# A change to a kernel

A Trainium2 kernel in Tile. Each change is traced through the code before it is run; then its result is given, and at the end why.

## The inputs

From the reference program:

~~~python
D_MODEL = 1024
BATCH = 1
SEQ = 1024
DEPTH = 1
MEM_LEN = 256
D_MIX = D_MODEL
GM_WIDTH = D_MIX // 2
CHUNK = 128
GM_HEAD_DIM = 128
GM_HEADS = GM_WIDTH // GM_HEAD_DIM
SSM_WIDTH = D_MIX // 4
SSM_GROUP = 16
SSM_GROUPS = SSM_WIDTH // SSM_GROUP
SSM_STATE = 64
XA_WIDTH = D_MIX - GM_WIDTH - SSM_WIDTH
XA_HEADS = 4
XA_HEAD_DIM = XA_WIDTH // XA_HEADS
IN_WIDTH = 3 * GM_WIDTH + 2 * SSM_WIDTH + 2 * XA_WIDTH
SPLITS = (GM_WIDTH, 2 * GM_WIDTH, 3 * GM_WIDTH,
          3 * GM_WIDTH + SSM_WIDTH, 3 * GM_WIDTH + 2 * SSM_WIDTH,
          3 * GM_WIDTH + 2 * SSM_WIDTH + XA_WIDTH)
DN_ALPHA = (2 * DEPTH) ** 0.25
DN_BETA = (8 * DEPTH) ** -0.25
LN_EPS = 1e-5
DT_MIN = 0.001
DT_MAX = 0.1
_first_inputs = first_inputs
_narrow_inputs = first_inputs
HEAD_DIM = 64
HG_HEADS = 4
HG_KEY = 64
HG_VAL = 64
SB_HEADS = 6
FOX_HEADS = 6
HG_KW = HG_HEADS * HG_KEY
HG_WIDTH = HG_HEADS * HG_VAL
SB_WIDTH = SB_HEADS * HEAD_DIM
FOX_WIDTH = FOX_HEADS * HEAD_DIM
HG_CHUNK = 64
def setup_inputs(seed=0):
    out = dict(first_inputs(seed))
    for name, value in second_inputs(seed + 1).items():
        if name != "x":
            out[name + "_2"] = value
    for name, value in third_inputs(seed + 2).items():
        if name != "x":
            out[name + "_3"] = value
    return out
def setup_inputs(seed=0):
    import zlib
    import numpy as np
    out = dict(_drawn_inputs(seed))
    spreads = {}
    factors = {}
    for name, (base, spread) in spreads.items():
        noise = np.random.default_rng([zlib.crc32(name.encode()), seed]).standard_normal(out[name].shape)
        drawn = base * np.exp(spread * noise) if base else spread * noise
        out[name] = __import__('jax').numpy.asarray(drawn.astype(out[name].dtype))
    for name, factor in factors.items():
        out[name] = (out[name] * factor).astype(out[name].dtype)
    return out
~~~

## The kernel

This version passes the check below. Parts that the changes do not touch are left out, as marked.

~~~python
import itertools
import math
from contextlib import ExitStack, contextmanager
import numpy as np
import concourse.bass as bass
import concourse.tile as tile
from concourse import act_sets, mybir
F32 = mybir.dt.float32
F32R = mybir.dt.float32r
BF16 = mybir.dt.bfloat16
AF = mybir.ActivationFunctionType
ALU = mybir.AluOpType
# ... lines 13 to 15 left out
P = 128
T = 1024
D = 1024
KT = 8
HF = 512
# ... lines 21 to 28 left out
def layout(i):
# ... lines 30 to 61 left out
    w2 = i["w_in_2"][0]
# ... lines 63 to 69 left out
    a["w_ff_2"] = wfm(np.concatenate([w2[:, 3328:], np.zeros((D, P - 6), np.float32)], axis=1))[0]
    kp = lambda w, g: c(w.reshape(KT // g, g, P, -1).transpose(0, 2, 1, 3)).reshape(KT // g, P, -1)
    a["w_hi"] = kp(w2[:, 512:768], 4)
    a["w_out_2"] = wfm(i["w_out_2"][0])
    a["w_ff1"] = wfm(i["w_ff1_2"][0])
    a["w_ff2"] = c(i["w_ff2_2"][0])
# ... lines 76 to 85 left out
    w3 = i["w_in_3"][0]
    put("norm_mix_g", cols(i["norm_mix_g_3"]))
    put("norm_ffn_g", cols(i["norm_ffn_g_3"]))
    put("ple_g", cols(i["ple_norm_g_3"]))
    put("final_g", cols(i["final_norm_g_3"]))
    put("q_g", cols(i["q_norm_g_3"]))
    put("kv_g", cols(i["kv_norm_g_3"]))
    for j in range(3):
        put(f"cw{j}", cols(i["conv_w_3"][0, j]))
        put(f"fw{j}", cols(i["ffn_conv_w_3"][0, j]))
    put("fcb", cols(i["ffn_conv_b_3"]))
    rot = (np.arange(32) + 16) % 32
    kr = w3[:, 1920:]
    a["w_in_3"] = wfm(np.concatenate([w3[:, :1920], kr, kr[:, rot], kr, kr[:, rot]], axis=1))
# ... lines 100 to 125 left out
def wfm(w):
    k, n = w.shape
    return np.ascontiguousarray(w.reshape(k // P, P, n // P, P).transpose(2, 1, 0, 3)).reshape(n // P, P, k)
def cols(v):
# ... lines 130 to 137 left out
class Norm:
    def __init__(self, row):
        self.xs = [[None, None] for _ in range(KT)]
        self.ms, self.cols = [None, None], [None, None]
        self.rst = OnUse(lambda hf: row(self.cols[hf]))
class Kern:
    def __init__(self, ctx, tc, d):
        self.tc, self.nc, self.d = tc, tc.nc, d
        nc = self.nc
        self.sb = ctx.enter_context(tc.tile_pool(name="sb", bufs=1))
        self.dr = ctx.enter_context(tc.tile_pool(name="dr", bufs=1, space=DRAM))
        self.ctx = ctx
        self.pools = {}
        self.wb = ctx.enter_context(tc.tile_pool(name="wb", bufs=3))
        self.pb = ctx.enter_context(tc.tile_pool(name="pb", bufs=1, space=PSUM))
        self.wturn = self.turn = 0
        self.bufs = {"X": 16, "S": 32}
        self.pools["S"] = ctx.enter_context(tc.tile_pool(name="sp", bufs=1))
        cn = self.sb.tile([P, len(CONSTS), P], F32, tag="cn", name="cn")
        for i, n in enumerate(CONSTS):
            setattr(self, n, cn[:, i, :])
        self.cn2 = cn[:, 0:2, :].rearrange("p n f -> p (n f)")
        vc = self.sb.tile([P, d["vecs"].shape[1]], F32, tag="vc", name="vc")
        self.cn, self.vc = cn, vc
        self.epsc = {}
        self.idb, self.cau, self.strict = (self.sb.tile([P, P], BF16, name=n) for n in ("idb", "cau", "strict"))
        for m, op in ((self.cau, ALU.is_ge), (self.strict, ALU.is_gt)):
            nc.gpsimd.memset(m, 0.0)
            nc.gpsimd.affine_select(m, m, [[-1, P]], op, NEG, base=0, channel_multiplier=1)
        self.nhalf = self.sb.tile([P, 8], F32, name="nhalf")
# ... lines 168 to 174 stand in the diff
        nc.sync.dma_start(self.cn, d["consts"].rearrange("p (n f) -> p n f", f=P))
        nc.sync.dma_start(self.vc, d["vecs"])
        nc.vector.tensor_copy(self.idb, self.ident)
    def v(self, name, i=0):
        o = VECS[name][0] + i
        return self.vc[:, o:o + 1]
    def vs(self, name):
# ... lines 182 to 189 left out
    def h(self, name, tag="G", dt=F32, shape=(P, HF)):
        return self.pools.get(tag, self.sb).tile(list(shape), dt, tag=tag, bufs=self.bufs[tag], name=name)
    def small(self, name, shape, dt=F32, bufs=2):
        return self.sb.tile(list(shape), dt, tag=f"s_{name}", bufs=bufs, name=name)
    @contextmanager
    def phase(self, name, nw=0, accs=LINEAR, side="left", **banks):
        with ExitStack() as cx:
            self.nw = nw
            if nw:
                self.wx = cx.enter_context(self.tc.tile_pool(name="w" + name, bufs=nw, side=side))
            self.px = cx.enter_context(self.tc.tile_pool(name="p" + name, bufs=1, space=PSUM))
            self.banks = banks
            self.accs = accs
            yield
    def pt(self, tag, shape=(P, HF)):
        pool, banks = (self.pb, BASE) if tag in BASE else (self.px, self.banks)
        return pool.tile(list(shape), F32, tag=tag, bufs=banks[tag], name="ps_" + tag)
    def acc(self):
        self.turn += 1
        return self.pt(self.accs[self.turn % len(self.accs)])
    def load_ln_exp(self, after=None):
        with ExitStack() as cx:
            if after is not None:
                cx.enter_context(self.tc.issue_after(after.ins))
            self.table = self.nc.scalar.add_instruction(mybir.InstLoadActFuncSet(name=self.nc.get_next_instruction_name(), act_func_set_id=LN_EXP_SET))
    def ln(self, out, x, **kw):
        if self.table is None:
# ... lines 217 to 219 left out
    def load_w(self, src, n=1024):
        nc = self.nc
        self.wturn += 1
        pool = self.wb if self.wturn % (3 + self.nw) < 3 else self.wx
        raw = self.wb.tile([P, KT * P], F32, tag="WR", bufs=2, name="wr")
        hi = pool.tile([P, KT * P], F32R, tag="WH", name="wh")
        lo = pool.tile([P, KT * P], F32R, tag="WL", name="wl")
        dst = raw[:, :n]
        if len(src.shape) == 3:
            dst = dst.rearrange("p (n c) -> p n c", n=src.shape[1])
        nc.sync.dma_start(dst, src)
        nc.scalar.copy(hi[:, :n], raw[:, :n])
        nc.vector.tensor_tensor(lo[:, :n], raw[:, :n], hi[:, :n].bitcast(F32), op=ALU.subtract)
# ... lines 233 to 236 left out
        mm(out, sh, ml, start=False, stop=False, **kw)
        mm(out, sl, mh, start=False, stop=stop, **kw)
    def product(self, w, xs, hf, evict, nk=KT, off=0):
        hi, lo = w
        ps = self.acc()
        for k in range(nk):
            xh, xl = xs[k][hf]
# ... lines 244 to 257 stand in the diff
        V, A = nc.vector, nc.scalar
        g = [self.v(gain, k) for k in range(KT)]
        B = {n: [] for n in ("11", "21", "22", "T1", "T2", "T3", "T4")}
        new = lambda dt=F32R: extra.tile([P, HF], dt, tag="E", bufs=self.n_extra, name="xe")
        def parts(n, src, scale=None):
            hi, lo = (self.h("xs" + c, "S", F32R) for c in "hl") if n in ("11", "21", "22", "T1") else (new(), new())
            if scale is None:
                A.copy(hi, src)
                V.tensor_tensor(lo, src, hi.bitcast(F32), op=ALU.subtract)
            else:
                A.mul(hi, src, scale)
                V.scalar_tensor_tensor(lo, src, scale, hi.bitcast(F32), op0=ALU.mult, op1=ALU.subtract)
            B[n].append((hi, lo))
        for k in range(4):
            parts("11", x[k][a], g[k])
        for k in range(4):
            parts("21", x[k + 4][a], g[k + 4])
        yield B
        tmp = lambda n, bufs: pool.tile([P, HF], F32, tag=n, bufs=bufs, name=n)
        for k in range(4):
# ... lines 278 to 283 stand in the diff
            A.mul(m, x[k][b], g[k])
            V.scalar_tensor_tensor(t3, x[k + 4][b], g[k + 4], m, op0=ALU.mult, op1=ALU.subtract)
# ... lines 286 to 313 stand in the diff
        hi, lo = w
# ... lines 315 to 342 stand in the diff
        for hf in halves:
            self.product(w, xs, hf, evict, nk)
            yield
    def gemm(self, *args, **kw):
        for _ in self.gemm_steps(*args, **kw):
            pass
    def pump(self, n=1):
        for _ in range(n):
            if self.side is None:
# ... lines 352 to 354 left out
            try:
                next(self.side)
            except StopIteration:
                self.side = None
            self.tc.cur_priority = max(p, self.tc.cur_priority - self.defer)
    @contextmanager
    def behind(self, by):
        p = self.tc.cur_priority
        self.tc.cur_priority = p + by
        yield
        self.tc.cur_priority = max(p, self.tc.cur_priority - by)
    def drain(self):
        while self.side is not None:
            self.pump()
    def split(self, x, name, scale=None, tag="S", eng="act", shape=(P, HF)):
        nc = self.nc
        hi = self.h(name + "h", tag, F32R, shape)
        lo = self.h(name + "l", tag, F32R, shape)
        if scale is None:
            if eng == "act":
                nc.scalar.copy(hi, x)
# ... lines 376 to 387 left out
    def inverse_rms(self, parts, count, eps=1e-6, heads=1, extra=None, tag="q", bank="t", blocks=4):
        nc = self.nc
        m = blocks * heads
        ones = self.ones[:, 0:1] if heads == 1 else self.blk[:, ::P // heads]
        ps = self.pt(bank)
        for i, a in enumerate(parts):
            for j in range(blocks):
                nc.tensor.matmul(ps[:, j * heads:(j + 1) * heads], a[:, j * P:(j + 1) * P], ones, start=i + j == 0, stop=i == len(parts) - 1, skip_group_check=True)
        v, u = (self.small(n + tag, (P, 4 * heads), bufs=4)[:, :m] for n in "vu")
        if extra is None:
            nc.vector.tensor_scalar(v, ps[:, :m], 1.0 / count, eps, op0=ALU.mult, op1=ALU.add)
        else:
            nc.vector.scalar_tensor_tensor(v, ps[:, :m], 1.0 / count, extra, op0=ALU.mult, op1=ALU.add)
        nc.gpsimd.tensor_tensor(u, v, self.nhalf[:, :m], op=ALU.pow)
        return v, u
    def rows(self, u, heads=1, bank="t", blocks=4):
        tp = self.pt(bank)
        m = P // heads
        if heads > 1:
            w = self.small("uw", (P, 4 * P), bufs=1)
            self.nc.vector.tensor_copy(w.rearrange("p (n f) -> p n f", f=m), u.rearrange("p (n o) -> p n o", o=1).to_broadcast([P, 4 * heads, m]))
        for j in range(blocks):
            c = w[:, j * P:(j + 1) * P] if heads > 1 else u[:, j:j + 1].to_broadcast([P, P])
            self.nc.tensor.transpose(tp[:, j * P:(j + 1) * P], c, self.ident)
        return tp
    def colsum(self, x, lhs=None, tag="t"):
        ps = self.pt(tag)
        self.nc.tensor.matmul(ps, self.ones if lhs is None else lhs, x, start=True, stop=True)
        return ps
    def block1(self):
        nc, d, tc = self.nc, self.d, self.tc
        xs = [[None, None] for _ in range(KT)]
# ... lines 420 to 422 left out
        with tc.tile_pool(name="b1", bufs=1) as p1:
            with self.phase("ba", accs=("G", "G", "g", "o"), G=2, m=2):
                w0 = self.load_w(d["w_in"][12])
                with tc.tile_pool(name="b1r", bufs=1) as pr:
                    for hf in range(2):
                        if hf:
                            self.load_consts()
                        for k in range(KT):
                            raw = pr.tile([P, HF], F32, tag="raw", bufs=4, name="raw")
                            nc.sync.dma_start(raw, d["xT"][k * P:(k + 1) * P, hf * HF:(hf + 1) * HF])
                            xs[k][hf] = self.split(raw, "xs")
                y = [[self.h("y", "X") for _ in range(2)] for _ in range(KT)]
                for ct in range(2):
                    def ev(hf, ps):
                        xb = p1.tile([P, 8, 64], F32, tag="xb", bufs=2, name="xb")
                        nc.scalar.copy(xb.rearrange("p j c -> p c j"), ps.rearrange("p (c j) -> p c j", j=8))
# ... lines 439 to 442 left out
                with tc.tile_pool(name="ssm", bufs=1) as pm:
# ... lines 444 to 454 left out
            with self.phase("bb", 1, accs=("g", "o"), s=1, G=2), tc.tile_pool(name="ck", bufs=1) as pk:
                with tc.tile_pool(name="b1g", bufs=1) as pgl:
# ... lines 457 to 470 left out
                    hb = self.small("hb", (P, 2), bufs=1)
# ... lines 472 to 481 left out
                with tc.tile_pool(name="ca", bufs=1) as pc, tc.tile_pool(name="b1v", bufs=1) as pv:
# ... lines 483 to 504 left out
        for _ in self.gate_steps(*args):
# ... lines 506 to 518 left out
        pb = self.pt("G")
        nc.tensor.matmul(pb, self.ones[0:1, :], bs, start=True, stop=True)
        bf = bh.rearrange("p h t -> p (h t)")
        nc.vector.scalar_tensor_tensor(bf, pb, 0.5, bf, op0=ALU.mult, op1=ALU.add)
# ... lines 523 to 525 left out
        for hf in range(2):
# ... lines 527 to 559 left out
    def ssm(self, pm, xbd, ybd):
        nc, d = self.nc, self.d
        V = nc.vector
# ... lines 563 to 569 left out
        def s16(shape=(P, 16)):
# ... lines 571 to 576 left out
        def mul(a, b, out=None):
            return tt(a, b, ALU.mult, out)
        def ts(a, s1, op0, s2=None, op1=None, out=None):
# ... lines 580 to 603 left out
        for _ in range(8):
# ... lines 605 to 609 left out
        ts(nr, 12582912.0, ALU.subtract, out=nr)
# ... lines 611 to 613 left out
        s2, c2t = s16(), s16()
        ab = s16()
        nc.scalar.activation(ab, r, AF.Abs)
        nc.scalar.activation(s2, r, AF.Sin, scale=0.5)
# ... lines 618 to 634 left out
        ts(fim, sg, ALU.mult, out=fim)
# ... lines 636 to 655 left out
        t1, t2 = s16(), s16()
# ... lines 657 to 669 left out
        for _ in range(9):
# ... lines 671 to 676 left out
        w1, w2 = s16((P, 16, 8)), s16((P, 16, 8))
# ... lines 678 to 692 left out
        for gb in range(4):
# ... lines 694 to 704 left out
            wb = f4("wb")
# ... lines 706 to 775 left out
    def v_stack(self, ps, vst, scale=1.0):
        nc = self.nc
        pv = ps.rearrange("p (h f) -> p h f", f=64)
        for o in range(2):
            a, b = (64, 0) if o else (0, 64)
            src = pv[:, o::2, :]
# ... lines 782 to 790 left out
    def cross_prep(self, pk):
# ... lines 792 to 794 left out
        with self.tc.tile_pool(name="cm", bufs=1) as pc:
            ms = []
            for q in range(4):
                raw = pc.tile([P, 2, 256], F32, tag="mraw", bufs=2, name="mraw")
# ... lines 799 to 804 left out
            for i in range(2):
# ... lines 806 to 813 left out
                nc.scalar.copy(hi, ps[:, :256])
# ... lines 815 to 819 left out
            for m in range(2):
                ps = self.acc()
# ... lines 822 to 833 left out
    def cross(self, pc, p1, xs, y, kst, vst):
        nc, d = self.nc, self.d
        for i in range(2):
            def ev(hf, ps):
# ... lines 838 to 841 left out
                qs = [pc.tile([P, HF], F32R, tag="qs", bufs=2, name="qs") for _ in range(2)]
                self.stack_pair(hi, lo, qs)
                for o in range(2):
                    h = 2 * i + o
                    pp = pc.tile([P, 4, 256], F32, tag="pp", bufs=2, name="pp")
                    sp = self.pt("s", (P, 4, 256))
# ... lines 848 to 857 left out
                    po = self.pt("o")
                    for m in range(2):
                        tp = self.pt("t")
# ... lines 861 to 863 left out
                    yo = p1.tile([P, HF], F32, tag="tmp", bufs=3, name="yo")
# ... lines 865 to 868 left out
    def av(self, pool, tp, vs, po, start, stop, c0=0):
        nc = self.nc
        if pool is None:
# ... lines 872 to 875 left out
        nc.scalar.copy(hi[:, c0:], tp[:, c0:])
# ... lines 877 to 879 left out
    def block1_end(self, pe, yt, nm, after):
        nc, d = self.nc, self.d
        x = [[None, None] for _ in range(KT)]
        w = d["w_out"]
        for hf in range(2):
            acc = pe.tile([P, HF], F32, tag="acc", bufs=2, name="acc")
            for n in range(KT):
# ... lines 887 to 892 left out
                if n == 1:
                    nc.vector.tensor_tensor(acc, x[0][hf], xr, op=ALU.add)
                elif n > 1:
                    nc.vector.tensor_tensor(acc, acc, xr, op=ALU.add)
            if hf:
                nm.rst[0]
            ps = self.colsum(acc, tag="o")
            mu = pe.tile([P, HF], F32, tag="mu", bufs=1, name="mu")
            nc.scalar.mul(mu, ps, 1.0 / D)
            for n in range(KT):
                nc.vector.tensor_tensor(x[n][hf], x[n][hf], mu, op=ALU.subtract)
            _, u = self.inverse_rms(self.squares(pe, [x[n][hf] for n in range(KT)]), D, 1e-5, bank="o")
            rstd = pe.tile([P, HF], F32, tag="rv", bufs=1, name="rv")
            nc.scalar.copy(rstd, self.rows(u, bank="o"))
            for n in range(KT):
                nc.vector.tensor_tensor(x[n][hf], x[n][hf], rstd, op=ALU.mult)
# ... lines 909 to 923 stand in the diff
            elif n == len(xs) - 1:
                nc.vector.tensor_tensor(acc[0], acc[0], s, op=ALU.add)
            else:
                nc.vector.tensor_tensor(acc[o], acc[o], s, op=ALU.add)
        nc.vector.tensor_tensor(acc[0], acc[0], acc[1], op=ALU.add)
        return acc[:1]
# ... lines 930 to 935 stand in the diff
        n.ms[hf], n.cols[hf] = self.inverse_rms(self.squares(pool, [x[k][hf] for k in range(KT)]), D, tag="n", bank="o")
    def norm(self):
        def row(u):
            r = self.sb.tile([P, HF], F32, tag="rst", bufs=2, name="rst")
            self.nc.scalar.copy(r, self.rows(u, bank="o"))
            return r
        return Norm(row)
# ... lines 943 to 945 left out
    def block2_start(self, nm):
        self.yd = self.dr.tile([D, T], F32, name="yd")
        self.hd = {}
        for a in ("s", "f"):
            self.hd[a] = dict(q=self.dr.tile([6, P, T], F32, name="q" + a), k=self.dr.tile([6, 2, 64, T], F32, name="k" + a),
                              v=self.dr.tile([P, KT, 6, P], F32, name="v" + a))
        with self.tc.tile_pool(name="b2s", bufs=1) as p:
            for _ in self.prep(p, nm, "s", (0,)):
                pass
            nm.rst[1]
    def prep(self, p, nm, a, halves):
        name, n = {"s": ("sb", 8), "f": ("fox", 17)}[a]
        late = []
        yield from self.qk_prep(p, nm.xs, nm.rst, n, name + "_q_g", self.hd[a], True, halves, late)
        yield from self.qk_prep(p, nm.xs, nm.rst, n + 3, name + "_k_g", self.hd[a], False, halves, late)
        yield from self.v_prep(p, nm.xs, nm.rst, n + 6, self.hd[a]["v"], halves, late)
    def block2(self, nm, nm3, xd, after):
        nc, d, tc = self.nc, self.d, self.tc
        yd, hd = self.yd, self.hd
        cw = []
        with tc.tile_pool(name="cwp", bufs=1) as pcw:
            with self.phase("m2", accs=("g", "o"), s=2), tc.tile_pool(name="b2", bufs=1, side="right") as p2, tc.tile_pool(name="hv", bufs=1, side="right") as pv:
                xs, rst = nm.xs, nm.rst
                vt = self.hgrn_values(pv, xs, nm.cols)
                def rest():
                    yield from self.prep(p2, nm, "s", (1,))
                    yield from self.fox_gates(pcw, p2, xs, rst, cw)
                    yield from self.prep(p2, nm, "f", (0, 1))
                self.side = rest()
                with tc.tile_pool(name="hg", bufs=1) as ph:
# ... lines 976 to 978 left out
            x2 = [[None, None] for _ in range(KT)]
            yt = [[None, None] for _ in range(KT)]
            w = d["w_out_2"]
            with self.phase("a2", accs=("g",), s=2), tc.tile_pool(name="a2", bufs=1) as pa, tc.tile_pool(name="op", bufs=1) as po, tc.tile_pool(name="l2", bufs=1) as pl:
                self.side = self.row_pairs(po, w, xd, yd, yt, x2, ((0, (0, 1)), (0, (2, 3, 4))))
                self.staggered([self.causal_head(pl, pa, hd["s"], h, yd, 256, None) for h in range(6)])
                self.staggered([self.causal_head(pl, pa, hd["f"], h, yd, 640, cw) for h in range(6)])
                self.drain()
                for k in (5, 6, 7):
                    self.load_rows(po, yd, yt, (k,))
        x2 = self.ffn2(w, xd, yt, x2, nm3, after)
        return x2
    def ffn2(self, w, xd, yt, x2, nm3, after):
        nc, d, tc = self.nc, self.d, self.tc
        V, A = nc.vector, nc.scalar
        nm = self.norm()
# ... lines 995 to 1016 stand in the diff
                        z = pf.tile([P, HF], F32, tag="fa", bufs=8, name="fa")
                        if t is not None:
                            V.tensor_tensor(z, ps, t, op=ALU.add)
# ... lines 1020 to 1026 stand in the diff
                    V.tensor_tensor(h["12"], h["12"], h["11"], op=ALU.subtract)
# ... lines 1028 to 1063 stand in the diff
            def s2(k):
                V.tensor_tensor(s[k], s[k], r1[k][:, lo], op=ALU.subtract)
                return s[k]
            def s4(k):
                V.tensor_tensor(s[k], r2[k][:, lo], s[k], op=ALU.subtract)
                return s[k]
            def s3(k):
                V.tensor_tensor(s[k], r1[k][:, lo], r1[k][:, hi], op=ALU.subtract)
                return s[k]
            sa = sc = None
            for n, make, into, set_, first, final in (("11", lambda k: r1[k][:, lo], (0, ha), "a", True, False), ("21", lambda k: r2[k][:, lo], (0, ha), "c", True, True),
                                               ("T1", s1, (4, hb), "c", True, False), ("T2", s2, (0, hb), "a", False, False), ("22", s4, (0, hb), "c", False, True),
                                               ("T3", s3, (4, hb), "a", False, False), ("T4", lambda k: r2[k][:, hi], (4, ha), "a", False, True)):
                if first:
                    b = [self.pt("G") for _ in range(4)] if set_ == "a" else [self.pt(t) for t in "gtto"]
                    if set_ == "a":
                        sa = b
                    else:
                        sc = b
                ps = sa if set_ == "a" else sc
# ... lines 1084 to 1091 stand in the diff
                        wh, wl = self.h("wph", "S", F32R), self.h("wpl", "S", F32R)
                        A.copy(wh, src)
                        V.tensor_tensor(wl, src, wh.bitcast(F32), op=ALU.subtract)
                        f = j + o == 0
                        l = final and j + o == len(ks) - 1
                        c = slice(o * HF, (o + 1) * HF)
                        for q in range(4):
                            cq = slice(q * P, (q + 1) * P)
                            self.mm3(ps[q], wh[:, cq], wl[:, cq], xh[:, c], xl[:, c], first and f, l, skip_group_check=True)
# ... lines 1101 to 1103 left out
    def down(self, ws, hid, x, order):
        nc = self.nc
        for n, hf in order:
            c = slice(n * P, (n + 1) * P)
            ps = self.acc()
            for i, (wh, wl) in enumerate(ws):
                self.mm3(ps, wh[:, c], wl[:, c], *hid[hf][i], i == 0, i == len(ws) - 1)
            nc.vector.tensor_tensor(x[n][hf], x[n][hf], ps, op=ALU.add)
    def load_rows(self, po, yd, yt, ks, halves=(0, 1)):
        for hf in halves:
            for k in ks:
# ... lines 1115 to 1117 left out
    def row_pairs(self, po, w, xd, yd, yt, x, pairs):
        for wait, ks in pairs:
            yield from range(wait)
            self.load_rows(po, yd, yt, ks)
            yield from self.out_part(w, xd, yt, x, ks)
    def out_part(self, w, xd, yt, x, ks, halves=(0, 1)):
        nc = self.nc
        per = KT // len(ks)
        for n in range(KT):
            if n % per == 0:
                wt = self.load_w(w[n:n + per, :, ks[0] * P:(ks[-1] + 1) * P].rearrange("n p c -> p n c"), per * len(ks) * P)
            for hf in halves:
                if x[n][hf] is None:
# ... lines 1131 to 1134 left out
            for hf in halves:
                self.product(wt, [yt[k] for k in ks], hf, ev, len(ks), n % per * len(ks))
                yield
    def qk_prep(self, p, xs, rst, nt, gain, dst, is_q, halves, late):
# ... lines 1139 to 1144 left out
        for i in range(3):
            def ev(hf, ps):
                t, sq = f("pq", bufs=3), f("pw", bufs=6)
                nc.vector.tensor_tensor(t, ps, rst[hf], op=ALU.mult)
                nc.scalar.activation(sq, t, AF.Square)
                _, u = self.inverse_rms([sq], 64, heads=2)
                late.append(lambda f=ev2: f(hf, t, u))
            def ev2(hf, t, u, i=i):
                nc.vector.scalar_tensor_tensor(t, t, gn, self.rows(u, 2), op0=ALU.mult, op1=ALU.mult)
                hi, lo = f("pw", F32R, 6), f("pw", F32R, 6)
                nc.scalar.copy(hi, t)
                nc.gpsimd.tensor_tensor(lo, t, hi.bitcast(F32), op=ALU.subtract)
                c = slice(hf * HF, (hf + 1) * HF)
                for o in range(2):
                    s = slice(64 * o, 64 * o + 64)
                    for j, z in enumerate((hi, lo)):
# ... lines 1161 to 1163 left out
            for hf in halves:
                self.product(w, xs, hf, ev)
                if len(late) > 1:
                    late.pop(0)()
                yield
    def tok_gemm_steps(self, xs, wt, n, per, evict):
        nc = self.nc
        for hf in range(2):
            for tt in range(4):
                ps = self.acc()
# ... lines 1174 to 1183 left out
                yield
    def v_prep(self, p, xs, rst, nt, dst, halves, late):
        nc = self.nc
        for i in range(3):
            def ev(hf, ps):
# ... lines 1189 to 1194 left out
                for o in range(2):
                    a, b = (64, 0) if o else (0, 64)
                    src = tp.rearrange("p (j o f) -> p j o f", o=2, f=64)[:, :, o, :]
# ... lines 1198 to 1239 left out
    def causal_head(self, pl, pa, src, h, yd, row, fox):
        nc = self.nc
        qs = []
        for hf in range(2):
# ... lines 1244 to 1246 left out
        kk = []
# ... lines 1248 to 1255 left out
        parts = []
        for hf in range(2):
# ... lines 1258 to 1284 left out
        for hf, (pps, dens) in enumerate(parts):
# ... lines 1286 to 1311 left out
        for _ in self.tok_gemm_steps(xs, wt, 256, 4, evv):
            pass
        return vt
    def hgrn(self, ph, xs, rst, vt, yd):
        nc, d = self.nc, self.d
        V, A = nc.vector, nc.scalar
# ... lines 1318 to 1326 left out
        V.tensor_tensor(nl[0], lg, lg, op=ALU.subtract)
        A.activation(nl[0], nl[0], AF.Exp)
        V.reciprocal(nl[1], nl[0])
        V.tensor_tensor(nl[0], nl[0], nl[1], op=ALU.mult)
        V.tensor_tensor(nl[1], nl[0], nl[0], op=ALU.subtract)
# ... lines 1332 to 1342 left out
        for i in range(2):
# ... lines 1344 to 1389 left out
            s_prev = ph.tile([P, P], F32, tag="S", bufs=9, name="S")
# ... lines 1391 to 1403 left out
                    s_new = ph.tile([P, P], F32, tag="S", bufs=9, name="S")
# ... lines 1405 to 1409 left out
            at = ph.tile([P, KT, 2, P], F32, tag="at", bufs=1, name="at")
# ... lines 1411 to 1417 left out
            for li in range(7):
# ... lines 1419 to 1421 left out
                B, Dv = vw(b), vw(dd)
# ... lines 1423 to 1427 left out
                for o in range(2):
                    r = slice(64 * o, 64 * o + 64)
                    w4 = lambda z: z[r].rearrange("p (n m w l) -> p n m w l", m=m, w=2, l=L)[:, :, :, 1, :]
# ... lines 1431 to 1443 left out
            for hf in range(2):
# ... lines 1445 to 1452 left out
                sq, y = f2("hf1"), sg[hf]
# ... lines 1454 to 1473 left out
    def block3(self, x, nm, xd, out):
        nc, d, tc = self.nc, self.d, self.tc
        V, A = nc.vector, nc.scalar
# ... lines 1477 to 1484 left out
        with tc.tile_pool(name="b3", bufs=1, side="right") as p3:
            with self.phase("l3", 1, side="right", G=4):
# ... lines 1487 to 1492 left out
                with tc.tile_pool(name="lat", bufs=1) as pl:
# ... lines 1494 to 1496 left out
        nm, n3 = self.norm(), self.norm()
# ... lines 1498 to 1500 left out
        with self.phase("m3", accs=("g",), s=2), tc.tile_pool(name="a3", bufs=1) as pa, tc.tile_pool(name="op", bufs=1) as po:
# ... lines 1502 to 1507 left out
        with self.phase("f3", 2, G=4), tc.tile_pool(name="n3", bufs=1) as pn, tc.tile_pool(name="op", bufs=1) as po, tc.tile_pool(name="f3h", bufs=1) as ph, ExitStack() as cu:
            pf = cu.enter_context(tc.tile_pool(name="f3", bufs=1))
# ... lines 1510 to 1590 left out
                s = acc if n == 0 else pn.tile([P, HF], F32, tag="sq", bufs=2, name="sq")
# ... lines 1592 to 1595 left out
            def final(hf, c, acc, last, bank):
                yield
                m = (c.stop - c.start) // P
                _, u = self.inverse_rms([acc[:, c], last[:, c]], D, bank=bank, blocks=m)
# ... lines 1600 to 1610 left out
            for hf in range(2):
                acc = pn.tile([P, HF], F32, tag="sqa" + str(hf), bufs=1, name="acc")
# ... lines 1613 to 1633 left out
        V = nc.vector
# ... lines 1635 to 1655 left out
    def latents(self, pl, xs, rst, e2, qd, kd, krd, vd):
        nc, d = self.nc, self.d
        V, A = nc.vector, nc.scalar
# ... lines 1659 to 1672 left out
        def lat(tiles, gain):
            n = len(tiles)
            raw = [[f2("lraw", 6) for _ in range(2)] for _ in range(n)]
# ... lines 1676 to 1680 left out
            cols = []
            for hf in range(2):
                acc = None
                for i in range(n):
# ... lines 1685 to 1691 left out
                    if acc is None:
                        acc = s
                    else:
                        nc.vector.tensor_tensor(acc, acc, s, op=ALU.add)
                _, u = self.inverse_rms([acc], n * P, extra=e2[hf], tag="l" + gain)
# ... lines 1697 to 1710 left out
        sp, rho, rc = lat((14,), "kv_g")
        sq, rhq, _ = lat((12, 13), "q_g")
# ... lines 1713 to 1721 left out
        for hf in range(2):
# ... lines 1723 to 1757 left out
    def mla_head(self, pa, h, qd, kd, krd, vd, yd):
        nc = self.nc
        odd = h % 2
        qs, ks = [], []
# ... lines 1762 to 1768 left out
        for hf in range(2):
# ... lines 1770 to 1774 left out
        parts = []
        for hf in range(2):
# ... lines 1777 to 1794 left out
        for hf, (pps, dens) in enumerate(parts):
# ... lines 1796 to 1805 left out
def tile_kernel(ctx, tc, d, out):
# ... lines 1807 to 1816 left out
    with kb.phase("be", 3, G=4), tc.tile_pool(name="b1e", bufs=1) as pe:
# ... lines 1818 to 1837 left out
~~~

## The check

Each version is built for the chip and then run in the instruction-level simulator with its race detector on. The run must end, and the outputs must be finite and agree with the reference within bounds. A version can fail by a data race, a semaphore race, a deadlock, NaN or inf, wrong values, a read of memory that it has not written, or a refusal by the build. The simulator fills memory that was never written with NaN and refuses most reads of bytes that still belong to an earlier tile. Tile gives a tile its slot at its first write; tiles of one tag take their slots in the order in which the code first writes them, while other ready work may be reordered; a deadlock over slots is found when the kernel is built.

## Change 1, to the kernel above

~~~diff
--- before.py
+++ after.py
@@ -168,7 +168,7 @@
         nc.gpsimd.memset(self.nhalf, -0.5)
         self.onesw = self.ones[:, 0:1].to_broadcast([P, HF])
         self.table = None
-        self.side = None
+        self.side = self.fpool = None
         self.defer = DEFER
     def load_consts(self):
         nc, d = self.nc, self.d
@@ -244,14 +244,18 @@
             c = slice((off + k) * P, (off + k + 1) * P)
             self.mm3(ps, hi[:, c], lo[:, c], xh, xl, k == 0, k == nk - 1)
         evict(hf, ps)
-    def split_w(self, src):
-        n = src.shape[1]
+    def split_w(self, *srcs):
+        n = sum(z.shape[1] for z in srcs)
         self.wturn += 1
         pool = self.wb if self.wturn % (3 + self.nw) < 3 else self.wx
         hi = pool.tile([P, KT * P], F32R, tag="WH", name="wh")[:, :n]
         lo = pool.tile([P, KT * P], F32R, tag="WL", name="wl")[:, :n]
-        self.nc.scalar.copy(hi, src)
-        self.nc.vector.tensor_tensor(lo, src, hi.bitcast(F32), op=ALU.subtract)
+        o = 0
+        for z in srcs:
+            c = slice(o, o + z.shape[1])
+            self.nc.scalar.copy(hi[:, c], z)
+            self.nc.vector.tensor_tensor(lo[:, c], z, hi[:, c].bitcast(F32), op=ALU.subtract)
+            o = c.stop
         return hi, lo
     def blocks_of_input(self, pool, extra, x, gain, a, b):
         nc = self.nc
@@ -278,6 +282,8 @@
             t = tmp("bt", 2)
             V.tensor_tensor(t, x[k][b], x[k][a], op=ALU.subtract)
             parts("T1", t, g[k])
+        for k in range(4):
+            parts("22", x[k + 4][b], g[k + 4])
         t2s = []
         for k in range(4):
             m, t3, t2 = tmp("bt", 2), tmp("bt3", 2), tmp("bt2", 4)
@@ -286,28 +292,29 @@
             V.scalar_tensor_tensor(t2, x[k][a], g[k], t3, op0=ALU.mult, op1=ALU.add)
             parts("T2", t2)
             parts("T3", t3)
+            V.scalar_tensor_tensor(t2, x[k + 4][a], g[k + 4], t2, op0=ALU.mult, op1=ALU.subtract)
             t2s.append(t2)
-        for k in range(4):
-            parts("22", x[k + 4][b], g[k + 4])
-        for k in range(4):
-            t = t2s[k]
-            V.scalar_tensor_tensor(t, x[k + 4][a], g[k + 4], t, op0=ALU.mult, op1=ALU.subtract)
+        for t in t2s:
             parts("T4", t)
         yield B
-    def blocks_of_weights(self, src1, src2, pool):
+    def blocks_of_weights(self, src1, src2, s):
         nc = self.nc
         V = nc.vector
         r1, r2 = (self.wb.tile([P, KT * P], F32, tag="WR", bufs=2, name="wr") for _ in range(2))
         nc.sync.dma_start(r1, src1)
         nc.sync.dma_start(r2, src2)
-        s = pool.tile([P, 4, HF], F32, tag="ss", bufs=1, name="ss")
         lo, hi = slice(0, HF), slice(HF, 2 * HF)
-        V.tensor_tensor(s[:, 0], r2[:, lo], r2[:, hi], op=ALU.add)
-        V.tensor_tensor(s[:, 1], s[:, 0], r1[:, lo], op=ALU.subtract)
-        V.tensor_tensor(s[:, 2], r1[:, hi], s[:, 1], op=ALU.subtract)
-        V.tensor_tensor(s[:, 3], r1[:, lo], r2[:, lo], op=ALU.subtract)
-        f = s.rearrange("p n c -> p (n c)")
-        w1, w2, w3, w4 = (self.split_w(z) for z in (r1, f[:, :2 * HF], f[:, 2 * HF:], r2[:, hi]))
+        s1, s2, s4, s3 = s if isinstance(s, list) else [s[:, i] for i in range(4)]
+        V.tensor_tensor(s1, r2[:, lo], r2[:, hi], op=ALU.add)
+        V.tensor_tensor(s2, s1, r1[:, lo], op=ALU.subtract)
+        V.tensor_tensor(s4, r1[:, hi], s2, op=ALU.subtract)
+        V.tensor_tensor(s3, r1[:, lo], r2[:, lo], op=ALU.subtract)
+        if isinstance(s, list):
+            pairs = [(s1, s2), (s4, s3)]
+        else:
+            f = s.rearrange("p n c -> p (n c)")
+            pairs = [(f[:, :2 * HF],), (f[:, 2 * HF:],)]
+        w1, w2, w3, w4 = (self.split_w(*z) for z in ((r1,), *pairs, (r2[:, hi],)))
         cut = lambda w, c: (w[0][:, c], w[1][:, c])
         return {"11": cut(w1, lo), "12": cut(w1, hi), "22": w4, "S1": cut(w2, lo), "S2": cut(w2, hi), "S4": cut(w3, lo), "S3": cut(w3, hi)}
     def block_product(self, ps, w, xs, start, stop):
@@ -315,28 +322,36 @@
         for k, (xh, xl) in enumerate(xs):
             c = slice(k * P, (k + 1) * P)
             self.mm3(ps, hi[:, c], lo[:, c], xh, xl, start and k == 0, stop and k == len(xs) - 1, skip_group_check=True)
-    def block_gemm(self, pool, w, B, out):
+    def block_gemm(self, pool, w, B, out, early=None):
         A = self.nc.scalar
         def keep(ps, n):
-            t = pool.tile([P, HF], F32, tag=n, bufs=1, name=n)
+            t = early() if early else pool.tile([P, HF], F32, tag=n, bufs=1, name=n)
             A.copy(t, ps)
             return t
+        mul = self.block_product
         a = self.pt("G")
-        self.block_product(a, w["11"], B["11"], True, False)
+        mul(a, w["11"], B["11"], True, False)
         p1 = keep(a, "kp1")
+        if early:
+            b = self.pt("g")
+            mul(b, w["12"], B["21"], True, True)
         c = self.pt("G")
-        self.block_product(c, w["S1"], B["T1"], True, False)
+        mul(c, w["S1"], B["T1"], True, False)
         p5 = keep(c, "kp5")
-        self.block_product(a, w["S2"], B["T2"], False, False)
+        if early:
+            mul(c, w["S4"], B["22"], False, True)
+        mul(a, w["S2"], B["T2"], False, False)
         u2 = keep(a, "ku2")
-        b = self.pt("g")
-        self.block_product(b, w["12"], B["21"], True, True)
+        if not early:
+            b = self.pt("g")
+            mul(b, w["12"], B["21"], True, True)
         out("11", b, p1)
-        self.block_product(a, w["S3"], B["T3"], False, False)
+        mul(a, w["S3"], B["T3"], False, False)
         out("22", a, p5)
-        self.block_product(c, w["S4"], B["22"], False, True)
+        if not early:
+            mul(c, w["S4"], B["22"], False, True)
         out("12", c, u2)
-        self.block_product(a, w["22"], B["T4"], False, True)
+        mul(a, w["22"], B["T4"], False, True)
         out("21", a, None)
     def gemm_steps(self, src, xs, evict, nk=KT, halves=(0, 1)):
         w = self.load_w(src, nk * P)
@@ -909,15 +924,12 @@
                 nc.scalar.activation(x[n][hf], x[n][hf], AF.Identity, scale=self.v("ln_g", n), bias=self.v("ln_b", n))
             after(pe, x, hf)
         return x
-    def squares(self, pool, xs, extra=None):
+    def squares(self, pool, xs):
         nc = self.nc
         acc = [None, None]
         for n, x in enumerate(xs):
             o = n % 2
-            if extra is None:
-                s = pool.tile([P, HF], F32, tag=f"sqa{o}" if acc[o] is None else "sq", bufs=1 if acc[o] is None else 2, name="sq")
-            else:
-                s = extra.tile([P, HF], F32, tag="E", bufs=self.n_extra, name="sq")
+            s = pool.tile([P, HF], F32, tag=f"sqa{o}" if acc[o] is None else "sq", bufs=1 if acc[o] is None else 2, name="sq")
             nc.scalar.activation(s, x, AF.Square)
             if acc[o] is None:
                 acc[o] = s
@@ -930,6 +942,9 @@
     def close_x(self):
         self.xpool.__exit__(None, None, None)
         del self.pools["X"]
+        if self.fpool is not None:
+            self.fpool.__exit__(None, None, None)
+            self.fpool = None
     def norm_half(self, pool, x, gain, n, hf):
         for k in range(KT):
             n.xs[k][hf] = self.split(x[k][hf], "xs", scale=self.v(gain, k))
@@ -995,22 +1010,33 @@
         ha, hb = 1, 0
         xf = self.dr.tile([D, T], F32, name="xf")
         hd = {n: self.dr.tile([16, P, HF], F32, name="h" + n) for n in ("11", "21", "22", "T1", "T2", "T3", "T4")}
+        rows = [{}, {}]
         self.n_extra = 24
         with self.phase("f2", 2, G=4), tc.tile_pool(name="fe", bufs=1) as pe:
+            new = lambda: pe.tile([P, HF], F32, tag="E", bufs=self.n_extra, name="xe")
             with tc.tile_pool(name="n2", bufs=1) as pn:
-                steps = None
+                steps = wts = None
                 for hf in (ha, hb):
                     for _ in self.out_part(w, xd, yt, x2, (5, 6, 7), (hf,)):
                         pass
-                    _, nm.cols[hf] = self.inverse_rms(self.squares(pn, [x2[k][hf] for k in range(KT)], pe), D, tag="n", bank="o")
+                    sq = [new() for _ in range(KT)]
+                    for k in range(KT):
+                        A.activation(sq[k], x2[k][hf], AF.Square)
+                    _, nm.cols[hf] = self.inverse_rms(sq, D, tag="n", bank="o")
                     if steps is None:
                         steps = self.blocks_of_input(pn, pe, x2, "norm2_g", ha, hb)
+                    else:
+                        wts = self.blocks_of_weights(d["w_ff1"][0], d["w_ff1"][16], [new() for _ in range(4)])
+                        kept = [new() for _ in range(3)]
                     B = next(steps)
                     self.spill(x2, xf, hf)
             self.close_x()
+            self.fpool = tc.tile_pool(name="fp", bufs=1, side="right")
+            fp = self.fpool.__enter__()
             with tc.tile_pool(name="ff", bufs=1, side="right") as pf:
                 for p in range(16):
-                    wts = self.blocks_of_weights(d["w_ff1"][p], d["w_ff1"][p + 16], pf)
+                    if p:
+                        wts = self.blocks_of_weights(d["w_ff1"][p], d["w_ff1"][p + 16], pf.tile([P, 4, HF], F32, tag="ss", bufs=1, name="ss"))
                     h = {}
                     def act(n, ps, t):
                         hf = ha if n[1] == "1" else hb
@@ -1020,7 +1046,7 @@
                         V.scalar_tensor_tensor(z, ps if t is None else z, 0.0, nm.rst[hf], op0=ALU.max, op1=ALU.mult)
                         A.activation(z, z, AF.Square)
                         h[n] = z
-                    self.block_gemm(pf, wts, B, act)
+                    self.block_gemm(pf, wts, B, act, None if p else lambda: kept.pop(0))
                     t3, t2, t4 = (pf.tile([P, HF], F32, tag="fa", bufs=8, name="ft") for _ in range(3))
                     V.tensor_tensor(t3, h["22"], h["12"], op=ALU.subtract)
                     V.tensor_tensor(t2, t3, h["11"], op=ALU.add)
@@ -1028,36 +1054,55 @@
                     V.tensor_tensor(t4, h["21"], t2, op=ALU.subtract)
                     for n, z in (("11", h["11"]), ("T1", h["12"]), ("21", h["21"]), ("T2", t2), ("22", h["22"]), ("T3", t3), ("T4", t4)):
                         nc.sync.dma_start(hd[n][p], z)
+                    if p >= 10 and p < 14:
+                        k = p - 10
+                        rows[0][k] = fp.tile([P, 2 * HF], F32, tag="r1", bufs=4, name="r1")
+                        nc.sync.dma_start(rows[0][k], d["w_ff2"][k * P:(k + 1) * P, :])
         self.open_x()
         x = [[None, None] for _ in range(KT)]
         with self.phase("g2", 0, G=4):
             with tc.tile_pool(name="fd", bufs=1) as pd:
-                for n in range(KT):
-                    for hf in (ha, hb):
+                def load_x(n0, hf):
+                    for n in range(n0, n0 + 4):
                         x[n][hf] = self.h("x", "X")
                         nc.sync.dma_start(x[n][hf], xf[n * P:(n + 1) * P, hf * HF:(hf + 1) * HF])
-                self.block_down(pd, d["w_ff2"], hd, x, (range(0, 8), range(8, 16)), 16, ha, hb, 8)
+                self.block_down(pd, fp, d["w_ff2"], hd, x, load_x, (range(0, 8), range(8, 16)), 16, ha, hb, 8, rows)
             with tc.tile_pool(name="n2", bufs=1) as pn:
                 for hf in (hb, ha):
                     if hf == ha:
                         nm3.rst[hb]
                     after(pn, x, hf)
         return x
-    def block_down(self, pd, w, hd, x, groups, half, ha, hb, nb):
+    def block_down(self, pd, fp, w, hd, x, load_x, groups, half, ha, hb, nb, have):
         nc = self.nc
         V, A = nc.vector, nc.scalar
         lo, hi = slice(0, HF), slice(HF, 2 * HF)
         rows = lambda k: w[k * P:(k + 1) * P, :]
         for grp in groups:
             ks = list(grp)
-            r1, r2, s = {}, {}, {}
+            (r1, r2), s = have, {}
+            have = [{}, {}]
+            def load_h(n, j):
+                raw = self.wb.tile([P, 2 * HF], F32, tag="WR", bufs=2, name="hr")
+                kk = ks[j:j + 2]
+                nc.sync.dma_start(raw[:, :len(kk) * HF].rearrange("p (k c) -> p k c", c=HF), hd[n][kk[0]:kk[0] + len(kk)].rearrange("k p c -> p k c"))
+                return raw
+            h11 = [load_h("11", j) for j in (0, 2)]
+            for o, k in enumerate(ks):
+                if k not in r1:
+                    r1[k] = (fp if o < nb // 2 else pd).tile([P, 2 * HF], F32, tag="r1", bufs=nb // 2, name="r1")
+                    nc.sync.dma_start(r1[k], rows(k))
+            if load_x is not None:
+                load_x(0, ha)
             for k in ks:
-                r1[k], r2[k] = (pd.tile([P, 2 * HF], F32, tag=t, bufs=nb, name=t) for t in ("r1", "r2"))
+                r2[k] = pd.tile([P, 2 * HF], F32, tag="r2", bufs=nb, name="r2")
+                nc.sync.dma_start(r2[k], rows(k + half))
                 s[k] = pd.tile([P, HF], F32, tag="rs", bufs=nb, name="rs")
-            for k in ks:
-                nc.sync.dma_start(r1[k], rows(k))
-            for k in ks:
-                nc.sync.dma_start(r2[k], rows(k + half))
+            if load_x is not None:
+                load_x(4, hb)
+                load_x(0, hb)
+                load_x(4, ha)
+                load_x = None
             def s1(k):
                 V.tensor_tensor(s[k], r1[k][:, hi], r2[k][:, hi], op=ALU.add)
                 return s[k]
@@ -1084,8 +1129,7 @@
                 for j in range(0, len(ks), 2):
                     kk = ks[j:j + 2]
                     m = len(kk) * HF
-                    raw = self.wb.tile([P, 2 * HF], F32, tag="WR", bufs=2, name="hr")
-                    nc.sync.dma_start(raw[:, :m].rearrange("p (k c) -> p k c", c=HF), hd[n][kk[0]:kk[0] + len(kk)].rearrange("k p c -> p k c"))
+                    raw = h11.pop(0) if h11 else load_h(n, j)
                     xh, xl = self.split_w(raw[:, :m])
                     for o, k in enumerate(kk):
                         src = make(k)
~~~

### Trace

1. Hunks in order.
- `__init__`: adds `self.fpool = None`.
- `split_w`: several sources written into column slices of one WH/WL pair.
- `blocks_of_input`: "22" parts (tag S) move before the T2/T3 loop; the T4 subtraction moves into that loop, in place on `t2`.
- `blocks_of_weights`: scratch `s` is passed in, as a list of four E tiles or as an `ss` tile.
- `block_gemm`: with `early`, keeps come from `kept`; products "12" (bank g) and "S4" (bank c) move up.
- `squares`: `extra` removed.
- `close_x`: also closes `fpool`.
- `ffn2`: 8 E tiles `sq` per half go straight to `inverse_rms`; p=0 weights are built early with 4 E tiles; `kept` takes 3 E tiles; new right-side pool `fp` (r1, bufs 4), prefetched at p=10..13.
- `block_down`: `h11` prefetch (WR), r1 split between `fp` and `pd`, x loads deferred.

2. `split_w` shapes. Calls: (r1) n=1024; (s1,s2) 512+512; (s4,s3) 512+512; `r2[:, hi]` 512. The unpacking `s1, s2, s4, s3` gives w2 = [S1|S2] and w3 = [S4|S3], matching the `cut` calls. The old s[:,2] = r1hi − s[:,1] is the new s4. Values are unchanged.

3. `t2` in place. `parts("T2", t2)` reads t2 on ACT and DVE, then the DVE overwrites it; Tile tracks that write-after-read. The formula x[k+4][a]·g − t2 is the old one, and `bt2` has 4 bufs for 4 live tiles.

4. `inverse_rms` with 8 parts. `start=i + j == 0` clears the bank's bits once. At i=0, columns 1..3 overwrite; i=1..7 accumulate. The Trainium skill, PSUM — Partial Sum Buffer, lists this as a working idiom when groups use disjoint columns, and the columns are j=0..3. The sum over 8 parts divided by D equals the old sum.

5. Tag E, 24 slots, in write order. sq(ha) 8, released after its matmuls; sq(hb) 8, likewise. Then s1, s2, s4, s3 (4), released after `split_w` reads them. Then T2 and T3 parts: 4×2×2 = 16; T4 parts: 8. These 24 are read in every p up to 15. `kept` has 3 more, first written in `block_gemm` at p=0 by `A.copy(t, ps)`, which the code places after all T parts. If first writes follow code order, 24 long-lived tiles hold all 24 slots before `kept[0]` is written, and 27 tiles are needed.

6. Does anything free an E slot by then? The four s tiles need WH/WL slots: nw=2, `wturn % 5`, wb 3 bufs, wx 2 bufs, so w1..w4 fit once the `out_part` weights retire. They are released, but T parts take those slots: 4 + 20 = 24 occupied, and the last four T4 tiles reuse the s slots. Every T tile is released only after p=15's products `mul(a, w["S2"], B["T2"]...)`, "S3"/"T3" and "22"/"T4".

7. Follow the chain. `p1 = keep(a, "kp1")` waits for an E slot. `mul(a, w["S2"], B["T2"], False, False)` writes bank a after p1 reads it, so it waits on the keep. At p=0 `out("11", b, p1)` needs p1. The release of any T tile needs its p=0 reader, and for T2, T3 and T4 that reader is a matmul into `a`, which waits on the p1 copy. No E tile can retire: a cycle over slots.

8. Is the order of writes really that? `kept = [new() for _ in range(3)]` is called before `B = next(steps)`. The reordering of "12" and "S4" shows the intent that the keeps run before the T parts are made. The slot is given at first write, though, not at the tile() call, and tiles of one tag are first written in code order. `B = next(steps)` for hb writes all 24 T tiles before the loop over p is traced. The p1 copy is therefore the 25th concurrent claim. The count agrees with `self.n_extra = 24`, which the passing version filled exactly with the T parts after its square tiles had retired; the diff leaves it at 24. Even with keeps first, p5 would be held until `out("22", a, p5)` after T3 and u2 until `out("12", c, u2)`, leaving room only if released before the last T4 tiles; that order is not the code's order.

9. Pool scope. `kept` tiles come from `pe`, which stays open through the p loop. `fp` opens on the right before `ff` and outlives it and phase f2, whose pools are on the default left side. `fp` closes at the next `close_x`, whose caller is left out, as is `open_x`. `fp` adds 4×4 KiB = 16 KiB during ff, while `pd`'s r1 shrinks from 32 to 16 KiB; the total cannot be formed from the printed lines.

10. `block_gemm` values with `early`. c = S1·T1 is kept as p5, then S4·22 accumulates; Tile orders the ACT read before the PE write to the bank. `out("22", a, p5)` uses the copy; `out("12", c, u2)` sees the full c. b uses its own bank with start True. The values are sound.

11. `block_down`, WR with 2 bufs. `h11` loads j=0 and j=2 for "11". The first n is "11": j=0 pops, j=2 pops, j=4 and j=6 load anew. Group 2's prefetch follows the last T4 raws, which retire after `split_w`. No cycle arises there.

12. r1. Group 1: k=0..3 are in `rows[0]` from p=10..13; o=4..7 take `pd`'s 4 slots. Group 2: `have` is empty, so o<4 reuse `fp` and the rest reuse `pd` after group 1's S3 reads. The x loads cover (0,ha), (4,hb), (0,hb), (4,ha), all 16 tiles, traced before the product loop that uses them. Each is written before its first read.

13. Weighing. Values and PSUM flags hold. A possible space or pool-order refusal from `fp` rests on unprinted lines. The E-tag cycle of steps 5–8 follows from printed lines: 24 T tiles live until p=15, and the p1 copy they depend on needs a 25th slot. The forecast is a deadlock over slots, found at build.

Verdict before the run: it deadlocks (chance of passing: 22 in 100).

### Result

The version deadlocked.

~~~text
DeadlockException: Deadlock detected!
Tile ps_g_11553 (needed by I-11554, InstMatmult from kernel.py::236) is waiting for a slot of tag 'g' of pool 'pb' (bufs=1); all of that tag's slots are held by ps_g_11365.
Tile wh_11505 (needed by I-11507, InstTensorCopy from kernel.py::256) is waiting for a slot of tag 'WH' of pool 'wb' (bufs=3); all of that tag's slots are held by wh_11206, wh_11212, wh_11493.
Tile xe_11216 (needed by I-11364, InstTensorCopy from kernel.py::329) is waiting for a slot of tag 'E' of pool 'fe' (bufs=24); all of that tag's slots are held by xe_11265, xe_11266, xe_11269, xe_11270, xe_11280, xe_11281, xe_11284, xe_11285, xe_11295, xe_11296, xe_11299, xe_11300, xe_11310, xe_11311, xe_11314, xe_11315, xe_11319, xe_11320, xe_11323, xe_11324, xe_11327, xe_11328, xe_11331, xe_11332.
Tile wph_13786 (needed by I-13788, InstTensorCopy from kernel.py::1137) is waiting for a slot of tag 'S' of pool 'sp' (bufs=32); all of that tag's slots are held by xsh_10979, xsh_10983, xsh_10987, xsh_10991, xsh_10995, xsh_10999, xsh_11003, xsh_11007, xsh_11221, xsh_11227, xsh_11233, xsh_11239, xsh_11243, xsh_11247, xsh_11251, xsh_11255, xsl_10980, xsl_10984, xsl_10988, xsl_10992, xsl_10996, xsl_11000, xsl_11004, xsl_11008, xsl_11222, xsl_11228, xsl_11234, xsl_11240, xsl_11244, xsl_11248, xsl_11252, xsl_11256.
Tile wr_11633 (needed by I-11635, InstDMACopy from kernel.py::305) is waiting for a slot of tag 'WR' of pool 'wb' (bufs=2); all of that tag's slots are held by wr_11486, wr_11632.
Tile r1_14914 (needed by I-14915, InstDMACopy from kernel.py::1094) is waiting for a slot of tag 'r1' (without tag= or offset=, a tile's tag is its name) of pool 'fp' (bufs=4); all of that tag's slots are held by r1_12954, r1_13103, r1_13252, r1_13401.
If the tiles on a line above must be live at the same time, raise bufs= for their tag or give some of them another tag.
  line 1877, in kernel: with tile.TileContext(nc) as tc:
~~~

## Trying a fix

Step 5 found it: `xe_11216` is `kept[0]`, and the 24 slots of tag E in `fe` are held by T2, T3 and T4 parts. The three keeps need a home outside E; WR frees both slots after p=0's `split_w`, without added space.

~~~diff
--- before.py
+++ after.py
@@ -1028,5 +1028,6 @@
                     else:
                         wts = self.blocks_of_weights(d["w_ff1"][0], d["w_ff1"][16], [new() for _ in range(4)])
-                        kept = [new() for _ in range(3)]
+                        kr = [self.wb.tile([P, KT * P], F32, tag="WR", bufs=2, name="wr") for _ in range(2)]
+                        kept = [kr[0][:, :HF], kr[0][:, HF:], kr[1][:, :HF]]
                     B = next(steps)
                     self.spill(x2, xf, hf)
~~~

The 24 T parts now fill E alone. The two WR tiles are first written after p=0's sources and before p=1's, and their readers `out("11")`, `out("22")` and `out("12")` need nothing of p=1, so no cycle over WR arises. No pool grows. The remaining risk is the space and closing order of `fp`, which stays open until the next `close_x` among left-out lines. Chance of passing: 72 in 100.

The patched version passed the check.

The run confirms that no slot cycle remains and that space, the closing order of `fp` and the values hold; it was not run on a chip. The patch cures the fault and keeps the early path. It gives up an overlap: both WR slots stay taken until `out("22")` and `out("12")` of p=0 have read the keeps, so p=1's weight loads wait. The text before the run says that the keeps need a home outside E, which is too strict: the message also offers a larger `bufs=` for the tag, for which the printed lines do not show the space. The keeps of p=0 could also have stayed in their own tags of `pf`, which the later p still use. Neither was run.

## Why change 1 failed

The deciding rule is the check's: a tile gets its slot at its first write, in code order within a tag. So `kept = [new() for _ in range(3)]`, though it stands before `B = next(steps)`, reserves nothing.

Before the change the keeps had tags of their own, `kp1`, `kp5` and `ku2` in `pf`, so no copy out of bank `a` could wait for a slot that a T part holds.

On a chip. The build stops while the instructions are being ordered, so no program exists and nothing reaches a chip.

The trace in hindsight. Steps 5 to 8 decided it, and they hold.

The doubt of steps 9 and 13 about the space and pool order of `fp` rested on left-out lines, `open_x` and the caller of `close_x` among them. The patched version keeps the `self.fpool` lines and `fp`, and the check accepts them. It also keeps the `early` path, so step 10's reading of the values is borne out by the run. Step 12's "the product loop that uses them" rested on left-out lines. Step 8's keeps-first order was not run.

To carry over. When a change takes extra tiles from a tag that long-lived tiles already fill, count live tiles against `bufs` in order of first write, not of the `tile()` call. Then check whether the holders' readers wait on the new tile's writer.
